# A change to a kernel

A Trainium2 kernel in raw Bass. Each change is traced through the code before it is run; then its result is given, and at the end why.

## The inputs

From the reference program:

~~~python
D_MODEL = 1024
BATCH = 1
SEQ = 512
DEPTH = 1
CHUNK = 64
EPS = 1e-6
D_RNN = 1024
RNN_BLOCKS = 8
RNN_BW = D_RNN // RNN_BLOCKS
CONV_W = 4
RG_C = 8.0
GLA_HEADS = 4
GLA_DK = 128
GLA_DV = 256
GLA_RANK = 16
GLA_TAU = 16.0
N_EXPERTS = 128
TOP_K = 8
D_EXPERT = 256
D_SHARED = 256
ROUTED_SCALE = 2.5
MOE_BLOCK = 64
IN_SPLITS = (D_RNN, D_RNN, GLA_HEADS * GLA_DK, GLA_HEADS * GLA_DK, GLA_HEADS * GLA_DV, GLA_HEADS * GLA_DV, GLA_RANK, D_MODEL, D_MODEL)
N_IN = 2 * D_RNN + 2 * GLA_HEADS * GLA_DK + 2 * GLA_HEADS * GLA_DV + GLA_RANK + 2 * D_MODEL
kernel_name = 'hybrid_rglru_gla_moe_adaln_encoder'
_drawn_inputs = setup_inputs
def setup_inputs(seed: int = 0) -> dict:
    key = jax.random.key(seed)
    ks = jax.random.split(key, 32)
    L, D = DEPTH, D_MODEL
    def nrm(k, shape, scale):
        return jax.random.normal(k, shape, jnp.float32) * scale
    def gain(k, shape):
        return 1.0 + 0.02 * jax.random.normal(k, shape, jnp.float32)
    a_pow = jax.random.uniform(ks[12], (L, D_RNN), jnp.float32, minval=0.9, maxval=0.999)
    a0 = a_pow ** (1.0 / RG_C)
    rg_lambda = jnp.log(a0) - jnp.log1p(-a0)
    return {
        'x': nrm(ks[0], (BATCH, SEQ, D), 1.0),
        'c': nrm(ks[1], (BATCH, D), 1.0),
        'ada_w': nrm(ks[2], (L, D, 6 * D), 0.5 * D ** -0.5),
        'ada_b': nrm(ks[3], (L, 6 * D), 0.02),
        'norm1_g': gain(ks[4], (L, D)),
        'w_in': nrm(ks[5], (L, D, N_IN), D ** -0.5),
        'conv_w': nrm(ks[6], (L, CONV_W, D_RNN), CONV_W ** -0.5),
        'conv_b': nrm(ks[7], (L, D_RNN), 0.02),
        'rg_wa': nrm(ks[8], (L, RNN_BLOCKS, RNN_BW, RNN_BW), RNN_BW ** -0.5),
        'rg_ba': nrm(ks[9], (L, D_RNN), 0.02),
        'rg_wx': nrm(ks[10], (L, RNN_BLOCKS, RNN_BW, RNN_BW), RNN_BW ** -0.5),
        'rg_bx': nrm(ks[11], (L, D_RNN), 0.02),
        'rg_lambda': rg_lambda,
        'gla_w_up': nrm(ks[13], (L, GLA_RANK, GLA_HEADS * GLA_DK), GLA_RANK ** -0.5),
        'gla_b_up': nrm(ks[14], (L, GLA_HEADS * GLA_DK), 0.02),
        'gla_norm_g': gain(ks[15], (L, GLA_HEADS, GLA_DV)),
        'w_branch_a': nrm(ks[16], (L, D_RNN, D), D_RNN ** -0.5),
        'w_branch_b': nrm(ks[17], (L, GLA_HEADS * GLA_DV, D), (GLA_HEADS * GLA_DV) ** -0.5),
        'w_out': nrm(ks[18], (L, D, D), D ** -0.5),
        'norm2_g': gain(ks[19], (L, D)),
        'router_w': nrm(ks[20], (L, D, N_EXPERTS), D ** -0.5),
        'router_b': nrm(ks[21], (L, N_EXPERTS), 0.01),
        'exp_w_gu': nrm(ks[22], (L, N_EXPERTS, D, 2 * D_EXPERT), D ** -0.5),
        'exp_w_down': nrm(ks[23], (L, N_EXPERTS, D_EXPERT, D), D_EXPERT ** -0.5),
        'shared_w_gu': nrm(ks[24], (L, D, 2 * D_SHARED), D ** -0.5),
        'shared_w_down': nrm(ks[25], (L, D_SHARED, D), D_SHARED ** -0.5),
        'final_g': gain(ks[26], (D,)),
    }
def setup_inputs(seed=0):
    import zlib
    import numpy as np
    out = dict(_drawn_inputs(seed))
    spreads = {}
    factors = {'norm1_g': 3.348,
     'rg_ba': 49.061,
     'rg_bx': 37.958,
     'gla_b_up': 7.915,
     'gla_norm_g': 22.325,
     'final_g': 7.63,
     'conv_b': 4.903,
     'norm2_g': 6.638,
     'router_b': 4.176}
    for name, (base, spread) in spreads.items():
        noise = np.random.default_rng([zlib.crc32(name.encode()), seed]).standard_normal(out[name].shape)
        drawn = base * np.exp(spread * noise) if base else spread * noise
        out[name] = __import__('jax').numpy.asarray(drawn.astype(out[name].dtype))
    for name, factor in factors.items():
        out[name] = (out[name] * factor).astype(out[name].dtype)
    return out
~~~

## The kernel

This version passes the check below. Parts that the changes do not touch are left out, as marked.

~~~python
from contextlib import ExitStack
import concourse.bass as bass
from concourse import mybir
ALU = mybir.AluOpType
ACT = mybir.ActivationFunctionType
F32 = mybir.dt.float32
F32R = mybir.dt.float32r
BF16 = mybir.dt.bfloat16
U32 = mybir.dt.uint32
AX_X = mybir.AxisListType.X
P = 128
T = 512
TT = T // P
D = 1024
KT = D // P
NC = 512
CHUNK = 64
NCHUNK = T // CHUNK
HEADS = 4
DK = 128
DV = 256
# ... lines 22 to 24 left out
RG_C = 8.0
EPS = 1e-6
# ... lines 27 to 40 stand in the diff
W_RX, W_RG, W_Q, W_K, W_V, W_OG, W_LR, W_GA, W_GB = 0, 1024, 2048, 2560, 3072, 4096, 5120, 5136, 6160
ADA_AFTER = {("yb", 0): (4, 5), ("ga", 0): (6,), ("ya", 0): (7,), ("ga", 1): (8, 9), ("out", 0): (10, 11)}
PIECES = 4
PK = KT // PIECES
# ... lines 45 to 86 left out
def layer_program(nc, x, c, ada_w, ada_b, norm1_g, w_in, conv_w, conv_b, rg_wa, rg_ba, rg_wx, rg_bx,
# ... lines 88 to 90 left out
    J = {name: n for n, (name, _) in enumerate(jobs)}
    emptied_by = [engine for _, engine in jobs]
    emptied_n = [emptied_by[:n + 1].count(emptied_by[n]) for n in range(len(jobs))]
    with ExitStack() as ctx:
        def sb(name, shape, dt=F32, where=ctx):
            return where.enter_context(nc.sbuf_tensor(name, shape, dt))
        def sem(name):
            return ctx.enter_context(nc.semaphore(name))
        psum = ctx.enter_context(nc.psum_tensor("psum", [P, BANKS, NC], F32))
        u2_dram = nc.dram_tensor("u2_rows", (T, D), F32, kind="Internal").ap()
        slot_dram = nc.dram_tensor("expert_rows", (TT * TILE_SLOTS + 2, D), F32, kind="Internal").ap()
# ... lines 102 to 106 left out
        iota_row = sb("iota_row", [P, P])
        block_start = sb("block_start", [P, TABLE])
# ... lines 109 to 111 left out
        rstd = sb("rstd", [P, 8])
        mods = sb("mods", [P, 8, NC])
# ... lines 114 to 124 stand in the diff
        scale_w = sb("scale_w", [P, 2, KT, NC], F32, scale_place)
        scale_place.close()
        w_hi = sb("w_hi", [P, SPLITS, PK, NC], F32R, mix)
        w_lo = sb("w_lo", [P, SPLITS, PK, NC], F32R, mix)
# ... lines 129 to 163 left out
        later = sb("later", [P, P], F32, mix)
        in_chunk = sb("in_chunk", [P, 2], F32, mix)
        state = tmp_tok[:, :, :].rearrange("p s (h v) -> p s h v", h=HEADS)
# ... lines 167 to 192 stand in the diff
        sel = sb("sel", [P, TT, E], F32, moe)
        slot = sb("slot", [P, TT, E], F32, moe)
        mask = sb("mask", [P, TT, E], F32, moe)
# ... lines 196 to 215 stand in the diff
        xg_more = router[:].rearrange("p k e -> p (k e)"), mods[:, 0:2].rearrange("p a n -> p (a n)")
# ... lines 217 to 227 stand in the diff
        dve_emptied = sem("dve_emptied")
        act_own = sem("act_own")
# ... lines 230 to 273 left out
        u2_out = [sem(f"u2_out{s}") for s in range(2)]
        fg_in = sem("fg_in")
# ... lines 276 to 284 left out
        rel_ready = sem("rel_ready")
        pick_ready = sem("pick_ready")
        idx_psum = sem("idx_psum")
        idx_ready = sem("idx_ready")
# ... lines 289 to 301 stand in the diff
        hT_ready = sem("hT_ready")
        y_psum = sem("y_psum")
# ... lines 304 to 310 stand in the diff
        w_ready = sem("w_ready")
# ... lines 312 to 314 left out
        slots_in = [[sem(f"slots_in{t}_{g}") for g in range(SUM_GROUPS)] for t in range(TT)]
# ... lines 316 to 318 left out
        def bank(name):
            return psum[:, J[name] % BANKS, :]
        def wait_job(eng, name):
            eng.wait_ge(job_done, J[name] + 1)
        def wait_emptied(eng, name):
            n = J[name]
            eng.wait_ge(act_emptied if emptied_by[n] == "act" else dve_emptied, emptied_n[n])
# ... lines 326 to 331 left out
            def settle(self):
                self.eng.wait_ge(self.s, self.n)
# ... lines 334 to 359 left out
        def split_hi(act, name, pieces=range(PIECES)):
# ... lines 361 to 370 left out
        def split_lo(dve, name, pieces=range(PIECES)):
            for p in pieces:
                at = place_of(name, p)
                dve.wait_ge(hi_ready, PIECES * S[name] + p + 1)
                dve.tensor_tensor(w_lo[:, at], raw(p), w_hi[:, at].bitcast(F32), ALU.subtract).then_inc(pieces_done, 1)
        expert_gu = exp_w_gu[0].rearrange("e (p k) f -> e p k f", k=KT)
        expert_dn = exp_w_down[0].rearrange("e (p j) n -> e p j n", j=2)
        slot_rows = [slot_dram[t * TILE_SLOTS:t * TILE_SLOTS + P * TOP_K].rearrange("(p r) d -> p r d", r=TOP_K) for t in range(TT)]
# ... lines 379 to 387 stand in the diff
        IDX = J["table"] % BANKS
        X0, GU, HT, Y0 = [(IDX + n) % BANKS for n in BANK_STEPS]
        moe_bank = lambda n: psum[:, n, :]
        def live_blocks(eng, ask=True):
            live_n = eng.value_load(live_count[0:1, 0:1], min_val=1, max_val=MOE_BLOCKS)
            with eng.Fori(0, SPANS) as span:
                with eng.If(live_n > span * (SPAN * UNROLL)):
                    with eng.Fori(0, SPAN) as group:
                        i = span * SPAN + group
                        for s in range(UNROLL):
                            b = i * UNROLL + s
                            if not ask:
                                yield i, s, b
                                continue
                            with eng.If(live_n > b):
                                yield i, s, b
                    eng.nop()
        block = ctx.enter_context(nc.Block())
        @block.sync
        def _(sp):
# ... lines 408 to 422 left out
            for n, (name, src) in enumerate(chunks):
                for p in range(PIECES):
                    if n:
                        sp.wait_ge(pieces_done, PIECES * (n - 1) + p + 1)
                    else:
# ... lines 428 to 474 stand in the diff
                if t == 3:
# ... lines 476 to 483 left out
        def _(pool):
            count = Own(pool, pool_own)
            def own(ins):
                count(ins)
                count.settle()
# ... lines 489 to 500 left out
            own(pool.affine_select(ident[:], ident[:], [[-1, P]], ALU.not_equal, 1.0, base=0, channel_multiplier=1))
            own(pool.affine_select(later[:], later[:], [[-1, P]], ALU.is_gt, 0.0, base=0, channel_multiplier=1))
            own(pool.affine_select(tri[:], tri[:], [[1, P]], ALU.is_gt, 0.0, base=0, channel_multiplier=-1))
# ... lines 504 to 510 stand in the diff
            pool.memset(wlr_lo.bitcast(F32), 0.0).then_inc(lr_zero, 1)
            wait_job(pool, ("out", 1, TT - 1))
            pool.memset(xg[:], 0.0).then_inc(xg_zero, 1)
            own(pool.iota(tok_cols[:, :, 0:1], [[0, TT], [0, 1]], base=0, channel_multiplier=1, allow_small_or_imprecise_dtypes=True))
            own(pool.iota(tok_cols[:, :, 1:2], [[P, TT], [0, 1]], base=-NO_ROW, channel_multiplier=0, allow_small_or_imprecise_dtypes=True))
            pool.nop().then_inc(xg_zero, 1)
# ... lines 517 to 535 left out
            def step(n):
                if not isinstance(n, int) or n > 0:
                    pool.wait_ge(step_done, n)
                pool.tensor_tensor(step_word[:], ones[0:1, 0:1], ones[0:1, 0:1], ALU.mult).then_inc(step_done, 1)
            def gather(n, s, at):
                pool.wait_ge(idx_ready, n + 1)
                step(at)
                pool.indirect_dma_start(rows_of(s), None, u2_dram, bass.IndirectOffsetOnAxis(row_idx[:, s], 0),
                                        bounds_check=T - 1, oob_is_err=False).then_inc(gathered[s], 16)
# ... lines 545 to 553 stand in the diff
                pool.indirect_dma_start(slot_dram, bass.IndirectOffsetOnAxis(add_idx[:, s % 2], 0), y_rows[:, s % 2], None,
                                        bounds_check=TT * TILE_SLOTS - 1, oob_is_err=False).then_inc(scattered[s % 2], 16)
        @block.scalar
        def _(act):
# ... lines 558 to 757 left out
            keep_turned(2)
# ... lines 759 to 814 stand in the diff
                act.activation(y_rows[:, s % 2], psum[:, Y0:Y0 + 2, :].rearrange("p g n -> p (g n)"), ACT.Copy, scale=row_w[:, s % 2:s % 2 + 1]).then_inc(y_ready, 1)
            for t in range(TT):
                act.wait_ge(h2_res, t + 1)
                act.activation(tmp_tok[:, 0], x_tok[:, t], ACT.Square, accum_out=stat[:, t:t + 1]).then_inc(sums3, 1)
                act.wait_ge(sums3, t + 1)
                act.activation(rstd[:, t:t + 1], stat[:, t:t + 1], ACT.Sqrt, bias=eps[:], scale=1.0 / D).then_inc(roots3, 1)
        @block.vector
        def _(dve):
# ... lines 823 to 1114 left out
            def shared_up(j):
                wait_job(dve, ("sgu", 2 * j + 1))
                wait_emptied(dve, ("sgu", 2 * j))
                tt(shT[:, j], sgate[:, j], bank(("sgu", 2 * j + 1)), ALU.mult).then_inc(dve_emptied, 1)
# ... lines 1119 to 1124 left out
            own.settle()
            ts(w_sum[:], w_sum[:], ROUTED_SCALE, None, ALU.mult).then_inc(w_part, 1)
# ... lines 1127 to 1135 stand in the diff
            dve.tensor_copy(slot[:].rearrange("p t e -> p (t e)"), bank("pos")).then_inc(dve_emptied, 1)
# ... lines 1137 to 1242 stand in the diff
                stt(row_w[:, s % 2:s % 2 + 1], got[:, s, 2:3], got[:, s, 3:4], got[:, s, 4:5], ALU.add, ALU.add).then_inc(w_ready, 1)
                dve.wait_ge(scattered[s % 2], (2 * i + s // 2) * 16 + 16)
                stt(add_idx[:, s % 2], row_idx[:, s], float(TOP_K), got[:, s, 5:6], ALU.mult, ALU.add).then_inc(add_ready, 1)
# ... lines 1246 to 1256 stand in the diff
                own.settle()
                stt(x_tok[:, t], x_tok[:, t], rstd[:, t:t + 1], row_a[:], ALU.mult, ALU.mult).then_inc(out_ready, 1)
            dve.wait_ge(fg_in, 16)
            for t in range(TT):
                rows = slots_of(t)
# ... lines 1262 to 1279 left out
        def _(pe):
# ... lines 1281 to 1439 left out
            def shared_product(t, ks):
                at = (t // 2 + 2 * (t % 2)) * P
                if ks[0] == 0:
# ... lines 1443 to 1450 stand in the diff
                wait_emptied(pe, ("u2T", t, 1))
                for k in range(KT):
                    mm = pe.matmul(bank("router")[:, t * E:(t + 1) * E], u2T[:, k, t * P:(t + 1) * P], router[:, k], start=(k == 0), stop=(k == KT - 1))
# ... lines 1454 to 1471 left out
            for t in range(TT):
                for i in range(t + 1):
                    mm = pe.matmul(bank("pos")[:, t * E:(t + 1) * E], tri[:] if i == t else ones_b[:], mask_b[:, i], start=(i == 0), stop=(i == t))
# ... lines 1475 to 1478 left out
            product("bstart_row", lambda k: nb_rep[:], lambda k: tri[:], dst=bank("bstart_row")[:, 0:E], tiles=1)
            shared_product(0, range(6, KT - 1))
            pe.wait_ge(over_ready, 1)
            product("table", lambda k: ones_b[:, 0:1], lambda k: over[:], dst=bank("table")[0:1, 0:TABLE], tiles=1)
# ... lines 1483 to 1493 stand in the diff
                if not isinstance(n, int) or n:
                    pe.wait_ge(xT_ready, n)
# ... lines 1496 to 1513 stand in the diff
            shared_product(2, range(3))
            find(1)
# ... lines 1516 to 1519 left out
            wait_emptied(pe, "bstart_row")
            turn_rows(0, 0, 16)
            shared_product(3, range(7))
# ... lines 1523 to 1549 stand in the diff
            pe.wait_ge(xT_ready, live_n + 2)
            pe.wait_ge(idx_ready, live_n + AHEAD)
            pe.wait_ge(h_ready, live_n + 1)
            pe.wait_ge(dve_emptied, emptied_by.count("dve"))
# ... lines 1554 to 1572 left out
def kernel(**inputs):
# ... lines 1574 to 1579 left out
    for name in _INS:
        a = _np.ascontiguousarray(inputs[name])
        arrays[f"in_{name}"] = a
        args.append(nc.dram_tensor(f"in_{name}", a.shape, _mybir.dt.from_np(a.dtype), kind="ExternalInput").ap())
# ... lines 1584 to 1587 left out
~~~

## The check

Each version is built for the chip and then run in the instruction-level simulator with its race detector on. The run must end, and the outputs must be finite and agree with the reference within bounds. A version can fail by a data race, a semaphore race, a deadlock, NaN or inf, wrong values, a read of memory that it has not written, or a refusal by the build. The simulator fills memory that was never written with NaN and refuses most reads of bytes that still belong to an earlier tile.

## Change 1, to the kernel above

~~~diff
--- before.py
+++ after.py
@@ -27,14 +27,19 @@
 E = 128
 TOP_K = 8
 DE = 256
-MOE_BLOCKS = (T * TOP_K - E) // P + E
+STREAMS = 2
+W = P // STREAMS
+PARTS = (T * TOP_K - E) // W + E
+MOE_BLOCKS = -(-PARTS // STREAMS)
 UNROLL, SPAN = 4, 4
 SPANS = -(-MOE_BLOCKS // (UNROLL * SPAN))
 AHEAD = 4
+STEPS = SPANS * SPAN * UNROLL + 2 * UNROLL
+STAGES = 3
 BANK_STEPS = 5, 7, 1, 2
 TILE_SLOTS = P * TOP_K + TOP_K
 NO_ROW = 2 * T
-TABLE = SPANS * SPAN * UNROLL + 2 * UNROLL
+TABLE = STREAMS * STEPS
 SUM_GROUPS = 4
 ROUTED_SCALE = 2.5
 BANKS = 8
@@ -114,11 +119,8 @@
         g2_row = mods[:, 6:8, :].rearrange("p a b -> p (a b)")
         row_a = sb("row_a", [P, D])
         tmp_tok = sb("tmp_tok", [P, 2, D])
-        ring_place = ExitStack()
-        ring = sb("ring", [P, 2, KT, NC], F32, ring_place)
-        ring_place.close()
-        gu_hi = sb("gu_hi", [P, 2, KT, 2 * DE], F32R)
         mix = ExitStack()
+        ring = sb("ring", [P, 2, KT, NC], F32, mix)
         uT_hi = sb("uT_hi", [P, KT, T], F32R, mix)
         uT_lo = sb("uT_lo", [P, KT, T], F32R, mix)
         scale_place = ExitStack()
@@ -167,26 +169,23 @@
         CW, CB, BA, BX, LAM, GN, AB, N1, CC = 0, 32, 40, 48, 56, 64, 72, 88, 96
         mix.close()
         moe = ExitStack()
-        lo_place = ExitStack()
-        slots_b = sb("slots_b", [P, TOP_K, D], F32, lo_place)
-        lo_place.close()
-        gu_lo = sb("gu_lo", [P, 2, KT, 2 * DE], F32R, moe)
-        raw_second = slots_b[:, TOP_K // 2:].rearrange("p k (a n) -> p (k a) n", a=2)
-        raw_place = ExitStack()
-        slots_c = sb("slots_c", [P, TOP_K, D], F32, raw_place)
-        raw_place.close()
-        gu_raw = sb("gu_raw", [P, KT, 2 * DE], F32, moe)
-        w_dn = sb("w_dn", [P, 3, 2, D], F32, moe)
+        slots_place = ExitStack()
+        slots = sb("slots", [P, 3, TOP_K, D], F32, slots_place)
+        slots_place.close()
+        stage = sb("stage", [P, STAGES, 6, D], F32, moe)
+        w_now = sb("w_now", [P, STREAMS, 6, D], F32, moe)
+        gu_part = lambda q, k: w_now[:, q, k // 2, (k % 2) * NC:(k % 2 + 1) * NC]
+        dn_part = lambda q, j, g: w_now[:, q, 4 + j, g * NC:(g + 1) * NC]
         u2T = ring[:, 1]
-        sgu_w = w_dn[:, 1:3].rearrange("p o j (a n) -> p (o j a) n", a=2)
-        xT_hi = sb("xT_hi", [P, 2, KT, P], F32R, moe)
-        xT_lo = sb("xT_lo", [P, 2, KT, P], F32R, moe)
+        sgu_w = ring[:, 0]
+        xT = sb("xT", [P, 2, KT, P], F32, moe)
+        square = xT[:, 0].rearrange("p k n -> p (k n)")
+        w_left = xT[:, 1, 0:TT]
         xg = sb("xg", [P, 2, D], F32, moe)
+        sdown_w = xg
         y_rows = tmp_tok
-        w_left = slots_b[:, TOP_K // 2, 0:TT * E].rearrange("p (t e) -> p t e", t=TT)
-        shT = sb("shT", [P, 2, T], F32, moe)
-        sdown_w = sb("sdown_w", [P, 2, D], F32, moe)
-        square = sdown_w[:, 0]
+        shT = mods[:, 4:6]
+        rows = sb("rows", [P, D], F32, moe)
         router = sb("router", [P, KT, E], F32, moe)
         bias_row = sb("bias_row", [P, E], F32, moe)
         scores = sb("scores", [P, TT, E], F32, moe)
@@ -196,20 +195,19 @@
         mask_b = sb("mask_b", [P, TT, E], BF16, moe)
         top8 = sb("top8", [P, TT, TOP_K], F32, moe)
         w3 = sb("w3", [P, 4, TT, E], BF16, moe)
-        n_col = sb("n_col", [P, 8], F32, moe)
+        n_col = sb("n_col", [P, 16], F32, moe)
         nb_rep = sb("nb_rep", [P, P], BF16, moe)
         over = sb("over", [P, TABLE], BF16, moe)
-        expert_of = mods[0:1, 2, 0:TABLE].bitcast(U32)
-        live_of = mods[0:1, 3, 0:TABLE].bitcast(U32)
+        step_expert = mods[0:1, 2, 0:TABLE].bitcast(U32)
+        step_load = mods[0:1, 2, 256:256 + TABLE].bitcast(U32)
+        step_loads = mods[0:1, 3, 0:TABLE].bitcast(U32)
         pick = scores[:, 0:2].bitcast(BF16).rearrange("p a (b n) -> p (a b) n", b=2)
-        pick_cols = sb("pick_cols", [P, TT, 6], BF16, moe)
+        pick_cols = sb("pick_cols", [P, TT, STREAMS, 6], BF16, moe)
         tok_cols = sb("tok_cols", [P, TT, 2], F32, moe)
         w_sum = sb("w_sum", [P, TT], F32, moe)
         got = sb("got", [P, UNROLL, 8], F32, moe)
-        rel = sb("rel", [P, TT, 1], F32, moe)
+        rel = sb("rel", [P, TT, STREAMS], F32, moe)
         row_idx = sb("row_idx", [P, UNROLL, 1], U32, moe)
-        order_of = mods[0:1, 4, 0:TABLE].bitcast(U32)
-        fresh_of = mods[0:1, 5, 0:TABLE].bitcast(U32)
         add_idx = sb("add_idx", [P, 2, 1], U32, moe)
         live_count = sb("live_count", [1, 1], U32, moe)
         row_w = sb("row_w", [P, 2], F32, moe)
@@ -217,11 +215,12 @@
         gate_h = sel[:, 0:2].rearrange("p a n -> p (a n)")
         h_tok = sel[:, 2:4].rearrange("p a n -> p (a n)")
         hT = mask[:, 0:2]
-        live_row = square[0:1, 0:TABLE]
-        expert_row = square[0:1, 256:512]
-        fresh_row = square[0:1, 512:768]
-        sgate = sdown_w[:, 1].rearrange("p (j n) -> p j n", j=2)
-        slots_a = ring[:].rearrange("p r (s a) n -> p (r s) (a n)", a=2)
+        live_row = rows[0:1, 0:TABLE]
+        expert_row = rows[0:1, 256:256 + TABLE]
+        fresh_row = rows[0:1, 512:512 + TABLE]
+        turn_row = rows[0:1, 768:768 + TABLE]
+        by_step = lambda row, q: row[:, 0:TABLE].rearrange("o (n q) -> o q n", q=STREAMS)[:, q]
+        sgate = tmp_tok[:, 0].rearrange("p (j n) -> p j n", j=2)
         moe.close()
         job_done = sem("job_done")
         act_emptied = sem("act_emptied")
@@ -289,13 +288,13 @@
         gathered = [sem(f"gathered{s}") for s in range(UNROLL)]
         xT_psum = sem("xT_psum")
         xT_ready = sem("xT_ready")
-        xT_hi_ready = sem("xT_hi_ready")
-        gu_in = [sem(f"gu_in{p}") for p in range(PIECES)]
-        second_in = [sem(f"second_in{p}") for p in range(PIECES)]
-        gu_hi_ready = sem("gu_hi_ready")
-        gu_split = sem("gu_split")
-        w_loaded = [sem(f"w_loaded{s}") for s in range(UNROLL)]
-        gu_done = sem("gu_done")
+        first_gu = [[sem(f"first_gu{q}_{g}") for g in range(2)] for q in range(STREAMS)]
+        first_dn = [sem(f"first_dn{q}") for q in range(STREAMS)]
+        gu_in = [sem(f"gu_in{g}") for g in range(2)]
+        dn_in = sem("dn_in")
+        gu_moved = [sem(f"gu_moved{g}") for g in range(2)]
+        dn_moved = sem("dn_moved")
+        gu_used = sem("gu_used")
         silu_done = sem("silu_done")
         h_ready = sem("h_ready")
         hT_psum = sem("hT_psum")
@@ -304,7 +303,6 @@
         y_ready = sem("y_ready")
         scattered = [sem(f"scattered{s}") for s in range(2)]
         found = sem("found")
-        sgu_used = sem("sgu_used")
         w_part = sem("w_part")
         w_done = sem("w_done")
         first_ready = sem("first_ready")
@@ -379,9 +377,9 @@
         def rows_of(s):
             return (xg[:, 0], xg[:, 1], *xg_more)[s % UNROLL]
         def slots_of(t):
-            return (slots_a, slots_b, slots_c)[t % 3]
-        def gu_of(w, order, p):
-            return w[:, bass.ds(order % 2, 1), PK * p:PK * p + PK].rearrange("p o k f -> p (o k) f")
+            return slots[:, t % 3]
+        def staged(load, first, n):
+            return stage[:, bass.ds((load + 1) % STAGES, 1), first:first + n].rearrange("p o a n -> p (o a) n")
         x_rows = x[0].rearrange("(t p) d -> p t d", p=P)
         SMALL = 1 + 2 * TT
         VECS = 9
@@ -428,47 +426,50 @@
                         sp.wait_ge(row_sum, 1)
                     sp.dma_start(raw(p), src[:, PK * p:PK * p + PK]).then_inc(piece_in[p], 16)
             sp.wait_ge(pieces_done, PIECES * len(chunks))
-            wait_job(sp, ("out", 1, TT - 1))
             sp.dma_start(sgu_w, k_major(shared_w_gu[0])).then_inc(shared_in[0], 16)
             wait_emptied(sp, ("out", 1, TT - 1))
-            def load_piece(e, p, to=gu_raw, landed=gu_in):
-                sp.dma_start(to[:, PK * p:PK * p + PK], expert_gu[bass.ds(e, 1), :, PK * p:PK * p + PK].rearrange("o p k f -> p (o k) f")).then_inc(landed[p], 16)
+            def gu_half(e, g):
+                return expert_gu[bass.ds(e, 1), :, 4 * g:4 * g + 4].rearrange("o p k f -> p (o k f)")
+            def dn_whole(e):
+                return expert_dn[bass.ds(e, 1)].rearrange("o p j n -> p (o j n)")
             sp.wait_ge(first_ready, 1)
-            first = sp.value_load(expert_of[0:1, 0:1], min_val=0, max_val=E - 1)
-            for p in range(PIECES):
-                load_piece(first, p)
-            sp.dma_start(w_dn[:, 0], expert_dn[bass.ds(first, 1)].rearrange("o p j n -> p (o j) n")).then_inc(w_loaded[0], 16)
+            experts = []
+            for q in range(STREAMS):
+                if q == 1:
+                    sp.wait_ge(first_ready, 2)
+                experts.append(sp.value_load(step_expert[0:1, q:q + 1], min_val=0, max_val=E - 1))
+                for g in range(2):
+                    sp.dma_start(w_now[:, q, 2 * g:2 * g + 2].rearrange("p a n -> p (a n)"), gu_half(experts[q], g)).then_inc(first_gu[q][g], 16)
+            for q in range(STREAMS):
+                sp.dma_start(w_now[:, q, 4:6].rearrange("p a n -> p (a n)"), dn_whole(experts[q])).then_inc(first_dn[q], 16)
+            for g in range(2):
+                sp.nop().then_inc(gu_in[g], 16)
+            sp.nop().then_inc(dn_in, 16)
             sp.wait_ge(tables_ready, 1)
-            def load_gu(b):
-                fresh = sp.value_load(fresh_of[0:1, bass.ds(b, 1)], min_val=0, max_val=1)
-                with sp.If(fresh > 0):
-                    e = sp.value_load(expert_of[0:1, bass.ds(b, 1)], min_val=0, max_val=E - 1)
-                    order = sp.value_load(order_of[0:1, bass.ds(b, 1)], min_val=0, max_val=E)
-                    for p in range(PIECES):
-                        sp.wait_ge(gu_split, order * PIECES + p + 1)
-                        load_piece(e, p)
-            def load_down(b, s):
-                with sp.If(live_n > b):
-                    e = sp.value_load(expert_of[0:1, bass.ds(b, 1)], min_val=0, max_val=E - 1)
-                    fresh = sp.value_load(fresh_of[0:1, bass.ds(b, 1)], min_val=0, max_val=1)
-                    order = sp.value_load(order_of[0:1, bass.ds(b, 1)], min_val=0, max_val=E)
-                    sp.wait_ge(y_psum, b + 1)
-                    sp.dma_start(w_dn[:, bass.ds(order % 3, 1)].rearrange("p o j n -> p (o j) n"), expert_dn[bass.ds(e, 1)].rearrange("o p j n -> p (o j) n"),
-                                 cond=fresh > 0, bounds_check="skip_entire_dma").then_inc(w_loaded[s], 16)
-            fresh = sp.value_load(fresh_of[0:1, 1:2], min_val=0, max_val=1)
-            with sp.If(fresh > 0):
-                second = sp.value_load(expert_of[0:1, 1:2], min_val=0, max_val=E - 1)
-                for p in range(PIECES):
-                    load_piece(second, p, raw_second, second_in)
+            def load(n, q):
+                turn = sp.value_load(step_load[0:1, bass.ds(STREAMS * n + q, 1)], min_val=0, max_val=TABLE)
+                with sp.If(turn > 0):
+                    e = sp.value_load(step_expert[0:1, bass.ds(STREAMS * n + q, 1)], min_val=0, max_val=E - 1)
+                    for g in range(2):
+                        sp.wait_ge(gu_in[g], turn * 16)
+                        sp.wait_ge(gu_moved[g], turn)
+                        sp.dma_start(staged(turn, 2 * g, 2).rearrange("p a n -> p (a n)"), gu_half(e, g)).then_inc(gu_in[g], 16)
+                    sp.wait_ge(dn_in, turn * 16)
+                    sp.wait_ge(dn_moved, turn)
+                    sp.dma_start(staged(turn, 4, 2).rearrange("p a n -> p (a n)"), dn_whole(e)).then_inc(dn_in, 16)
+            load(1, 0)
+            wait_job(sp, ("sgu", TT - 1))
+            for q in range(1, STREAMS):
+                load(1, q)
+            for i, s, b in live_blocks(sp, ask=False):
+                for q in range(STREAMS):
+                    load(b + 2, q)
             live_n = sp.value_load(live_count[0:1, 0:1], min_val=1, max_val=MOE_BLOCKS)
-            load_gu(2)
-            wait_job(sp, ("sgu", TT - 1))
-            load_down(1, 1)
-            for i, s, b in live_blocks(sp, ask=False):
-                load_gu(b + 3)
-                load_down(b + 2, (s + 2) % UNROLL)
+            sp.wait_ge(xT_psum, live_n + 2)
+            for s in range(UNROLL):
+                sp.wait_ge(gathered[s], (live_n + AHEAD - 1 - s) // UNROLL * 16 + 16)
+            sp.dma_start(row_a[:], final_g.rearrange("(o d) -> o d", o=1).broadcast_to([P, D])).then_inc(fg_in, 16)
             sp.dma_start(sdown_w[:], shared_w_down[0].rearrange("(j p) n -> p j n", p=P)).then_inc(shared_in[1], 16)
-            live_n = sp.value_load(live_count[0:1, 0:1], min_val=1, max_val=MOE_BLOCKS)
             sp.wait_ge(scattered[0], (live_n + 1) // 2 * 16 + 16)
             sp.wait_ge(scattered[1], live_n // 2 * 16 + 16)
             for t in range(TT):
@@ -504,7 +505,7 @@
             own(pool.memset(in_chunk[0:CHUNK, 0:1], 1.0))
             own(pool.memset(in_chunk[CHUNK:P, 1:2], 1.0))
             own(pool.iota(iota_row[:], [[1, P]], base=1, channel_multiplier=0, allow_small_or_imprecise_dtypes=True))
-            own(pool.iota(block_start[:], [[P, TABLE]], base=0, channel_multiplier=0, allow_small_or_imprecise_dtypes=True))
+            own(pool.iota(block_start[:], [[W, TABLE]], base=0, channel_multiplier=0, allow_small_or_imprecise_dtypes=True))
             own(pool.memset(later[CHUNK:P, 0:CHUNK], 0.0))
             pool.nop().then_inc(consts_ready, 1)
             pool.wait_ge(row_sum, 3)
@@ -545,9 +546,17 @@
             for n in range(AHEAD):
                 gather(n, n, n)
             pool.wait_ge(tables_ready, 1)
+            def move_down(n):
+                pool.wait_ge(y_psum, n + 3)
+                for q in range(STREAMS):
+                    turn = pool.value_load(step_load[0:1, bass.ds(STREAMS * n + q, 1)], min_val=0, max_val=TABLE)
+                    with pool.If(turn > 0):
+                        pool.wait_ge(dn_in, turn * 16 + 16)
+                        pool.tensor_copy(w_now[:, q, 4:6], staged(turn, 4, 2)).then_inc(dn_moved, 1)
             for i, s, b in live_blocks(pool):
                 pool.wait_ge(xT_psum, b + 1)
                 gather(b + AHEAD, s, 2 * b + AHEAD)
+                move_down(b + 1)
                 pool.wait_ge(y_ready, b + 3)
                 pool.wait_ge(add_ready, b + 1)
                 step(2 * b + AHEAD + 1)
@@ -759,56 +768,39 @@
             keep_turned(3)
             wait_job(act, "router")
             act.activation(scores[:].rearrange("p t e -> p (t e)"), bank("router"), ACT.Sigmoid).then_inc(act_emptied, 1)
-            act.dma_start(row_a[:], final_g.rearrange("(o d) -> o d", o=1).broadcast_to([P, D])).then_inc(fg_in, 16)
             def shared_gate(j):
                 wait_job(act, ("sgu", 2 * j))
                 act.activation(sgate[:, j], bank(("sgu", 2 * j)), ACT.Silu).then_inc(act_emptied, 1)
+            act.wait_ge(u2_out[0], 32)
             shared_gate(0)
-            def rows_hi(n, s):
+            def rows_turned(n, s):
                 act.wait_ge(xT_psum, n + 1)
-                act.activation(xT_hi[:, s % 2].rearrange("p k n -> p (k n)"), psum[:, X0:X0 + 2, :].rearrange("p g n -> p (g n)"), ACT.Copy).then_inc(xT_hi_ready, 1)
-            def first_hi(pieces):
-                for p in pieces:
-                    act.wait_ge(gu_in[p], 16)
-                    act.activation(gu_hi[:, 0, PK * p:PK * p + PK], gu_raw[:, PK * p:PK * p + PK], ACT.Copy).then_inc(gu_hi_ready, 1)
-            def second_hi():
-                fresh = act.value_load(fresh_of[0:1, 1:2], min_val=0, max_val=1)
-                with act.If(fresh > 0):
-                    for p in range(PIECES):
-                        if p < PIECES - 1:
-                            act.wait_ge(sgu_used, p + 1)
-                        else:
-                            wait_job(act, ("sgu", TT - 1))
-                        act.wait_ge(second_in[p], 16)
-                        act.nop().then_inc(gu_in[p], 16)
-                        act.activation(gu_hi[:, 1, PK * p:PK * p + PK], raw_second[:, PK * p:PK * p + PK], ACT.Copy).then_inc(gu_hi_ready, 1)
-            def expert_hi(n, pieces):
-                fresh = act.value_load(fresh_of[0:1, bass.ds(n, 1)], min_val=0, max_val=1)
-                with act.If(fresh > 0):
-                    order = act.value_load(order_of[0:1, bass.ds(n, 1)], min_val=0, max_val=E)
-                    for p in pieces:
-                        act.wait_ge(gu_in[p], order * 16 + 16)
-                        act.activation(gu_of(gu_hi, order, p), gu_raw[:, PK * p:PK * p + PK], ACT.Copy).then_inc(gu_hi_ready, 1)
+                act.activation(xT[:, s % 2].rearrange("p k n -> p (k n)"), psum[:, X0:X0 + 2, :].rearrange("p g n -> p (g n)"), ACT.Copy).then_inc(xT_ready, 1)
+            def move_second(n):
+                act.wait_ge(gu_used, 2 * n)
+                for q in range(STREAMS):
+                    turn = act.value_load(step_load[0:1, bass.ds(STREAMS * n + q, 1)], min_val=0, max_val=TABLE)
+                    with act.If(turn > 0):
+                        act.wait_ge(gu_in[1], turn * 16 + 16)
+                        act.activation(w_now[:, q, 2:4], staged(turn, 2, 2), ACT.Copy).then_inc(gu_moved[1], 1)
             def silu(n):
-                act.wait_ge(gu_done, n + 1)
+                act.wait_ge(gu_used, 2 * n + 2)
                 if not isinstance(n, int) or n:
                     act.wait_ge(h_ready, n)
                 act.activation(gate_h, moe_bank(GU)[:, 0:DE], ACT.Silu).then_inc(silu_done, 1)
             act.nop().then_inc(y_ready, 2)
-            first_hi(range(PIECES))
-            rows_hi(0, 0)
+            rows_turned(0, 0)
             shared_gate(1)
+            rows_turned(1, 1)
             act.wait_ge(tables_ready, 1)
-            second_hi()
-            rows_hi(1, 1)
             silu(0)
+            move_second(1)
             for i, s, b in live_blocks(act):
-                rows_hi(b + 2, s)
+                rows_turned(b + 2, s)
                 act.wait_ge(hT_psum, b + 1)
                 act.activation(hT.rearrange("p j n -> p (j n)"), moe_bank(HT)[:, 0:2 * P], ACT.Copy).then_inc(hT_ready, 1)
-                expert_hi(b + 2, range(PIECES - 1))
                 silu(b + 1)
-                expert_hi(b + 2, (PIECES - 1,))
+                move_second(b + 2)
                 act.wait_ge(w_ready, b + 1)
                 act.wait_ge(scattered[s % 2], (2 * i + s // 2) * 16 + 16)
                 act.wait_ge(y_psum, b + 4)
@@ -1127,9 +1119,9 @@
             wait_job(dve, "count")
             dve.tensor_copy(n_col[:, 0:1], bank("count")[:, 0:1]).then_inc(dve_emptied, 1)
             wait_emptied(dve, "count")
-            own(ts(n_col[:, 4:8], block_start[:, 0:TT], n_col[:, 0:1], None, ALU.is_lt))
-            own.settle()
-            own(dve.tensor_reduce(n_col[:, 1:2], n_col[:, 4:8], AX_X, ALU.add))
+            own(ts(n_col[:, 8:16], block_start[:, 0:T // W], n_col[:, 0:1], None, ALU.is_lt))
+            own.settle()
+            own(dve.tensor_reduce(n_col[:, 1:2], n_col[:, 8:16], AX_X, ALU.add))
             own.settle()
             ts(nb_rep[:], ones_b[:], n_col[:, 1:2], None, ALU.mult).then_inc(nb_ready, 1)
             wait_job(dve, "pos")
@@ -1137,106 +1129,97 @@
             wait_job(dve, "bstart_col")
             tt(n_col[:, 3:4], bank("bstart_col")[:, 0:1], n_col[:, 1:2], ALU.add).then_inc(dve_emptied, 1)
             wait_emptied(dve, "bstart_col")
-            own(ts(n_col[:, 3:4], n_col[:, 3:4], float(P), None, ALU.mult))
+            own(ts(n_col[:, 3:4], n_col[:, 3:4], float(W), None, ALU.mult))
             own.settle()
             wait_job(dve, "bstart_row")
-            ts(sel[:, 0], bank("bstart_row")[:, 0:E], float(P), 1.0, ALU.mult, ALU.add).then_inc(dve_emptied, 1)
+            ts(sel[:, 0], bank("bstart_row")[:, 0:E], float(W), 1.0, ALU.mult, ALU.add).then_inc(dve_emptied, 1)
             wait_emptied(dve, "bstart_row")
             ts(over[:], block_start[:], n_col[:, 3:4], None, ALU.is_ge).then_inc(over_ready, 1)
             own(dve.tensor_tensor_scan(w3[:, 3].rearrange("p t e -> p (t e)"), mask_b[:].rearrange("p t e -> p (t e)"),
                                        mask_b[:].rearrange("p t e -> p (t e)"), -1.0, ALU.add, ALU.bypass))
             wait_job(dve, "table")
-            own(ts(expert_row[:, 0:TABLE], bank("table")[0:1, 0:TABLE], float(E - 1), None, ALU.min))
-            own.settle()
-            own(dve.tensor_copy(expert_of, expert_row[:, 0:TABLE]))
+            own(ts(expert_row, bank("table")[0:1, 0:TABLE], float(E - 1), None, ALU.min))
+            ts(live_row, bank("table")[0:1, 0:TABLE], float(E), None, ALU.is_lt).then_inc(dve_emptied, 1)
+            own.settle()
+            wait_emptied(dve, "table")
+            own(dve.tensor_copy(by_step(step_expert, 0), expert_row[:, 0:STEPS]))
+            own(dve.tensor_reduce(n_col[0:1, 2:3], live_row.rearrange("o (n q) -> o q n", q=STREAMS)[:, 0], AX_X, ALU.add))
             own.settle()
             dve.nop().then_inc(first_ready, 1)
-            dve.nop().then_inc(gu_split, PIECES)
+            own(dve.tensor_copy(live_count[:], n_col[0:1, 2:3]))
+            own.settle()
+            steps = dve.value_load(live_count[0:1, 0:1], min_val=1, max_val=MOE_BLOCKS)
+            own(dve.tensor_copy(by_step(step_expert, 1), expert_row[:, bass.ds(steps, STEPS)]))
+            own.settle()
+            dve.nop().then_inc(first_ready, 1)
             own(tt(slot[:], slot[:], sel[:, 0:1].broadcast_to([P, TT, E]), ALU.add))
             own.settle()
             own(tt(slot[:], slot[:], mask_b[:], ALU.mult))
             dve.wait_ge(xg_zero, 2)
-            own(dve.tensor_copy(pick_cols[:, :, 0:2], tok_cols[:]))
+            for q in range(STREAMS):
+                own(dve.tensor_copy(pick_cols[:, :, q, 0:2], tok_cols[:]))
             dve.wait_ge(w_done, 1)
             own.settle()
             def pick_rows(n):
-                e = dve.value_load(expert_of[0:1, bass.ds(n, 1)], min_val=0, max_val=E - 1)
+                chosen = [dve.value_load(step_expert[0:1, bass.ds(STREAMS * n + q, 1)], min_val=0, max_val=E - 1) for q in range(STREAMS)]
                 if not isinstance(n, int) or n:
                     dve.wait_ge(idx_psum, n)
-                ts(rel[:], slot[:, :, bass.ds(e, 1)], block_start[:, bass.ds(n, 1)], None, ALU.subtract).then_inc(rel_ready, 1)
-                dve.tensor_copy(pick_cols[:, :, 2:6], w3[:, :, :, bass.ds(e, 1)].rearrange("p w t o -> p t (w o)")).then_inc(pick_ready, 1)
-                dve.wait_ge(rel_ready, n + 1)
-                tt(pick, iota_row[:].unsqueeze(1).broadcast_to([P, TT, P]), rel[:].broadcast_to([P, TT, P]), ALU.is_equal).then_inc(pick_ready, 1)
+                for q in range(STREAMS):
+                    ts(rel[:, :, q:q + 1], slot[:, :, bass.ds(chosen[q], 1)], block_start[:, bass.ds(steps * q + n, 1)], None, ALU.subtract).then_inc(rel_ready, 1)
+                for q in range(STREAMS):
+                    dve.tensor_copy(pick_cols[:, :, q, 2:6], w3[:, :, :, bass.ds(chosen[q], 1)].rearrange("p w t o -> p t (w o)")).then_inc(pick_ready, 1)
+                dve.wait_ge(rel_ready, STREAMS * n + STREAMS)
+                tt(pick.rearrange("p t (q w) -> p t q w", q=STREAMS), iota_row[:, 0:W].unsqueeze(1).unsqueeze(1).broadcast_to([P, TT, STREAMS, W]),
+                   rel[:].unsqueeze(3).broadcast_to([P, TT, STREAMS, W]), ALU.is_equal).then_inc(pick_ready, 1)
             def find_rows(n, s):
                 dve.wait_ge(idx_psum, n + 1)
                 dve.tensor_copy(got[:, s, 0:6], moe_bank(IDX)[:, 0:6]).then_inc(found, 1)
                 dve.wait_ge(found, n + 1)
                 stt(row_idx[:, s], got[:, s, 0:1], float(NO_ROW), got[:, s, 1:2], ALU.add, ALU.add).then_inc(idx_ready, 1)
-            def rows_lo(n, s):
-                dve.wait_ge(xT_hi_ready, n + 1)
-                tt(xT_lo[:, s % 2].rearrange("p k n -> p (k n)"), psum[:, X0:X0 + 2, :].rearrange("p g n -> p (g n)"),
-                   xT_hi[:, s % 2].rearrange("p k n -> p (k n)").bitcast(F32), ALU.subtract).then_inc(xT_ready, 1)
-            def first_lo(pieces):
-                for p in pieces:
-                    dve.wait_ge(gu_hi_ready, p + 1)
-                    at = slice(PK * p, PK * p + PK)
-                    tt(gu_lo[:, 0, at], gu_raw[:, at], gu_hi[:, 0, at].bitcast(F32), ALU.subtract).then_inc(gu_split, 1)
-            def second_lo(pieces):
-                fresh = dve.value_load(fresh_of[0:1, 1:2], min_val=0, max_val=1)
-                with dve.If(fresh > 0):
-                    for p in pieces:
-                        dve.wait_ge(gu_hi_ready, PIECES + p + 1)
-                        at = slice(PK * p, PK * p + PK)
-                        tt(gu_lo[:, 1, at], raw_second[:, at], gu_hi[:, 1, at].bitcast(F32), ALU.subtract).then_inc(gu_split, 1)
-            def expert_lo(n, pieces):
-                fresh = dve.value_load(fresh_of[0:1, bass.ds(n, 1)], min_val=0, max_val=1)
-                with dve.If(fresh > 0):
-                    order = dve.value_load(order_of[0:1, bass.ds(n, 1)], min_val=0, max_val=E)
-                    for p in pieces:
-                        dve.wait_ge(gu_hi_ready, order * PIECES + p + 1)
-                        tt(gu_of(gu_lo, order, p), gu_raw[:, PK * p:PK * p + PK], gu_of(gu_hi, order, p).bitcast(F32), ALU.subtract).then_inc(gu_split, 1)
+            def move_first(n):
+                dve.wait_ge(gu_used, 2 * n - 1)
+                for q in range(STREAMS):
+                    turn = dve.value_load(step_load[0:1, bass.ds(STREAMS * n + q, 1)], min_val=0, max_val=TABLE)
+                    with dve.If(turn > 0):
+                        dve.wait_ge(gu_in[0], turn * 16 + 16)
+                        dve.tensor_copy(w_now[:, q, 0:2], staged(turn, 0, 2)).then_inc(gu_moved[0], 1)
             def gated_up(n):
                 dve.wait_ge(silu_done, n + 1)
                 if not isinstance(n, int) or n:
                     dve.wait_ge(hT_psum, n)
                 tt(h_tok, gate_h, moe_bank(GU)[:, DE:2 * DE], ALU.mult).then_inc(h_ready, 1)
             def tables():
-                own(ts(live_row, bank("table")[0:1, 0:TABLE], float(E), None, ALU.is_lt))
-                ts(live_of[0:1, :], bank("table")[0:1, 0:TABLE], float(E), None, ALU.is_lt).then_inc(dve_emptied, 1)
+                own(ts(n_col[0:1, 3:4], n_col[0:1, 2:3], float(W), None, ALU.mult))
+                own(tt(fresh_row[:, 1:TABLE], expert_row[:, 1:TABLE], expert_row[:, 0:TABLE - 1], ALU.not_equal))
+                own(dve.memset(fresh_row[:, 0:1], 0.0))
                 own.settle()
-                own(dve.tensor_reduce(n_col[0:1, 2:3], live_row, AX_X, ALU.add))
-                own(dve.memset(fresh_row[:, 0:1], 1.0))
-                own(tt(fresh_row[:, 1:TABLE], expert_row[:, 1:TABLE], expert_row[:, 0:TABLE - 1], ALU.not_equal))
+                own(tt(fresh_row, fresh_row, live_row, ALU.mult))
                 own.settle()
-                own(dve.tensor_copy(live_count[:], n_col[0:1, 2:3]))
-                own(tt(fresh_row[:, 0:TABLE], fresh_row[:, 0:TABLE], live_row, ALU.mult))
+                for q in range(STREAMS):
+                    own(stt(by_step(turn_row, q), block_start[0:1, 0:STEPS], n_col[0:1, 3:4], fresh_row[:, bass.ds(steps * q, STEPS)], ALU.is_lt, ALU.mult))
                 own.settle()
-                own(dve.tensor_copy(fresh_of, fresh_row[:, 0:TABLE]))
-                own(dve.tensor_tensor_scan(live_row, fresh_row[:, 0:TABLE], fresh_row[:, 0:TABLE], -1.0, ALU.add, ALU.bypass))
+                own(dve.memset(turn_row[:, 0:STREAMS], 0.0))
                 own.settle()
-                own(dve.tensor_copy(order_of, live_row))
+                own(dve.tensor_tensor_scan(live_row, turn_row, turn_row, 0.0, ALU.add, ALU.bypass))
                 own.settle()
-                wait_emptied(dve, "table")
+                own(dve.tensor_copy(step_loads, live_row))
+                own(tt(step_load, live_row, turn_row, ALU.mult))
+                own.settle()
                 dve.nop().then_inc(tables_ready, 1)
             pick_rows(0)
             find_rows(0, 0)
+            pick_rows(1)
             tables()
-            pick_rows(1)
             find_rows(1, 1)
             pick_rows(2)
-            first_lo(range(2))
             shared_up(0)
             find_rows(2, 2)
-            first_lo(range(2, PIECES))
-            rows_lo(0, 0)
             pick_rows(3)
-            second_lo(range(2))
             find_rows(3, 3)
-            rows_lo(1, 1)
-            second_lo(range(2, PIECES))
             pick_rows(AHEAD)
+            shared_up(1)
             gated_up(0)
-            shared_up(1)
+            move_first(1)
             for i, s, b in live_blocks(dve):
                 dve.wait_ge(idx_ready, b + 1)
                 dve.wait_ge(y_ready, b + 1)
@@ -1246,11 +1229,9 @@
                 dve.wait_ge(w_ready, b + 1)
                 dve.wait_ge(add_ready, b + 1)
                 find_rows(b + AHEAD, s)
-                rows_lo(b + 2, s)
                 pick_rows(b + AHEAD + 1)
-                expert_lo(b + 2, range(PIECES - 1))
                 gated_up(b + 1)
-                expert_lo(b + 2, (PIECES - 1,))
+                move_first(b + 2)
             def normed(t):
                 dve.wait_ge(roots3, t + 1)
                 own(dve.reciprocal(rstd[:, t:t + 1], rstd[:, t:t + 1]))
@@ -1443,8 +1424,6 @@
                     start_job(("sgu", t))
                 for k in ks:
                     mm = pe.matmul(bank(("sgu", t)), sgu_w[:, k, at:at + P], u2T[:, k], start=(k == 0), stop=(k == KT - 1))
-                    if t == TT - 1 and k % PK == PK - 1 and k < KT - 1:
-                        mm.then_inc(sgu_used, 1)
                 if ks[-1] == KT - 1:
                     end_job(mm)
             def route(t):
@@ -1483,11 +1462,13 @@
             shared_product(0, range(KT - 1, KT))
             shared_product(1, range(6))
             def find(n):
-                pe.wait_ge(pick_ready, 2 * n + 2)
+                pe.wait_ge(pick_ready, (STREAMS + 1) * (n + 1))
                 if not isinstance(n, int) or n:
                     pe.wait_ge(idx_ready, n)
                 for t in range(TT):
-                    mm = pe.matmul(moe_bank(IDX)[:, 0:6], pick[:, t], pick_cols[:, t], start=(t == 0), stop=(t == TT - 1))
+                    for q in range(STREAMS):
+                        at = slice(q * W, q * W + W)
+                        mm = pe.matmul(moe_bank(IDX)[at, 0:6], pick[:, t, at], pick_cols[:, t, q], start=(t == 0), stop=(t == TT - 1))
                 mm.then_inc(idx_psum, 1)
             def turn_rows(n, s, uses):
                 pe.wait_ge(gathered[s], uses)
@@ -1496,18 +1477,19 @@
                 for k in range(KT):
                     mm = pe.transpose(moe_bank(X0 + k // 4)[:, (k % 4) * P:(k % 4 + 1) * P], rows_of(s)[:, bass.ds(k, P, KT)], ident[:])
                 mm.then_inc(xT_psum, 1)
-            def gate_up(n, s, order):
-                pe.wait_ge(xT_hi_ready, n + 1)
-                pe.wait_ge(gu_hi_ready, order * PIECES + PIECES)
-                for m, (w, rows) in enumerate(((gu_hi, xT_hi), (gu_hi, xT_lo), (gu_lo, xT_hi))):
-                    if m == 1:
-                        pe.wait_ge(xT_ready, n + 1)
-                    elif m == 2:
-                        pe.wait_ge(gu_split, order * PIECES + 2 * PIECES)
-                    for k in range(KT):
-                        mm = pe.matmul(moe_bank(GU), rows[:, s % 2, k], w[:, bass.ds(order % 2, 1), k].rearrange("p o n -> p (o n)"),
-                                       start=(k == 0 and m == 0), stop=(k == KT - 1 and m == 2))
-                mm.then_inc(gu_done, 1)
+            def gate_up(n, s, loads):
+                pe.wait_ge(xT_ready, n + 1)
+                for g in range(2):
+                    if loads is None:
+                        for q in range(STREAMS):
+                            pe.wait_ge(first_gu[q][g], 16)
+                    else:
+                        pe.wait_ge(gu_moved[g], loads + STAGES)
+                    for k in range(4 * g, 4 * g + 4):
+                        for q in range(STREAMS):
+                            at = slice(q * W, q * W + W)
+                            mm = pe.matmul(moe_bank(GU)[at, :], xT[:, s % 2, k, at], gu_part(q, k), start=(k == 0), stop=(k == KT - 1))
+                    mm.then_inc(gu_used, 1)
             pe.nop().then_inc(y_psum, 3)
             find(0)
             shared_product(1, range(6, KT))
@@ -1523,27 +1505,33 @@
             turn_rows(1, 1, 16)
             shared_product(3, range(7, KT))
             find(3)
-            gate_up(0, 0, 0)
+            for g in range(2):
+                pe.nop().then_inc(gu_moved[g], STAGES)
+            pe.nop().then_inc(dn_moved, STAGES)
+            gate_up(0, 0, None)
             wait_emptied(pe, ("sgu", 1))
             wait_emptied(pe, ("sgu", 2))
             pe.wait_ge(tables_ready, 1)
+            for q in range(STREAMS):
+                pe.wait_ge(first_dn[q], 16)
             for i, s, b in live_blocks(pe):
-                order = pe.value_load(order_of[0:1, bass.ds(b, 1)], min_val=0, max_val=E)
-                after = pe.value_load(order_of[0:1, bass.ds(b + 1, 1)], min_val=0, max_val=E)
+                loads = pe.value_load(step_loads[0:1, bass.ds(STREAMS * b + STREAMS - 1, 1)], min_val=0, max_val=TABLE)
+                after = pe.value_load(step_loads[0:1, bass.ds(STREAMS * b + 2 * STREAMS - 1, 1)], min_val=0, max_val=TABLE)
                 turn_rows(b + 2, (s + 2) % UNROLL, 16 * (i + (s + 2) // UNROLL) + 16)
-                find(b + AHEAD)
                 pe.wait_ge(h_ready, b + 1)
                 for j in range(2):
                     mm = pe.transpose(moe_bank(HT)[:, j * P:(j + 1) * P], h_tok[:, bass.ds(j, P, 2)], ident[:])
                 mm.then_inc(hT_psum, 1)
+                find(b + AHEAD)
                 gate_up(b + 1, s + 1, after)
                 pe.wait_ge(hT_ready, b + 1)
-                pe.wait_ge(w_loaded[s], 16 * i + 16)
+                pe.wait_ge(dn_moved, loads + STAGES)
                 pe.wait_ge(y_ready, b + 2)
                 for g in range(2):
                     for j in range(2):
-                        mm = pe.matmul(moe_bank(Y0 + g), hT[:, j], w_dn[:, bass.ds(order % 3, 1), j, g * NC:(g + 1) * NC].rearrange("p o n -> p (o n)"),
-                                       start=(j == 0), stop=(j == 1))
+                        for q in range(STREAMS):
+                            at = slice(q * W, q * W + W)
+                            mm = pe.matmul(moe_bank(Y0 + g)[at, :], hT[:, j, at], dn_part(q, j, g), start=(j == 0), stop=(j == 1))
                 mm.then_inc(y_psum, 1)
             live_n = pe.value_load(live_count[0:1, 0:1], min_val=1, max_val=MOE_BLOCKS)
             pe.wait_ge(y_ready, live_n + 2)
~~~

### Trace

1. The diff in order.
- Constants: `W=64`, `STREAMS=2`, `PARTS=(4096-128)//64+128=190`, `MOE_BLOCKS=95`, `SPANS=6`, `STEPS=104`, `TABLE=208`.
- SBUF: `ring` moves into `mix`; `stage`, `w_now`, `xT` and `rows` are new; `sdown_w` lies on `xg`, `sgate` on `tmp_tok[:, 0]`, `shT` on `mods[:, 4:6]`, `sgu_w` on `ring[:, 0]`.
- Semaphores: `first_gu`, `first_dn`, `gu_in`, `dn_in`, `gu_moved`, `dn_moved` and `gu_used` replace the split set.
- SP: first loads, staged loads, late `row_a` and `sdown_w`.
- Pool: `block_start` step, `move_down`.
- ACT: `rows_turned`, `move_second`. DVE: tables per stream, `pick_rows`, `move_first`.
- PE: `find`, `gate_up` and down products in two 64-column halves.

2. Layout, from the start of `ring`. New: `stage` 3·24K = 0–72K, `w_now` 72–120K, `xT` 120–128K, `xg` 128–136K, `rows` 136–140K, `router` from 140K. Old: `gu_hi` 0–32K, `gu_lo` to 64K, `gu_raw` to 80K, `w_dn` to 104K, two xT to 120K, `xg` to 128K, `shT` to 132K, `sdown_w` to 140K, `router` from 140K. So `router` keeps its address, and its unseen load is undisturbed. `square` moves from 132K to 120K. Whether it meets a live `mix` tensor depends on `SPLITS` and lines left out; this stays open. Later small tiles grow by a few hundred bytes; the full total cannot be formed.

3. Does `stage` overwrite `sgu_w` or `u2T` (0–32K) while PE reads them? `load(1, 0)` can only have turn 1, placed in `(1+1)%3 = 2`, 48–72K. Turn 2 goes to stage 0, but `wait_job(sp, ("sgu", TT - 1))` stands before `load(1, 1)`. No overlap.

4. Was the removed `wait_job(sp, ("out", ...))` needed? It guarded `w_dn`. `sgu_w` now sits in the raw ring, and `pieces_done` at its full count says each raw piece was read by DVE, for the split pieces after `hi_ready` from ACT. The wait on out's emptying still stands before the expert loads.

5. Tables. `live_row` even entries sum to ceil(parts/2) = steps. With 151 parts, steps is 76; stream 1 takes parts 76–151, the last dead. A dead part is clamped to expert 127, and its slots minus 64·151 are at most 0, so no `iota_row` value matches. `got` is 0, `row_idx` 1024 is above 511 and `add_idx` 8192 is above 4127, so both DMAs skip it. `ds(steps, STEPS)` reaches 199 of 208; `block_start` at `steps*q+n` reaches 195. `mods` offset 256+208 fits 512, and `rows` 768+208 fits 1024.

6. Turns. `turn_row` keeps fresh entries with j below steps, zeroes step 0 in both streams, and the scan counts in issue order step by step. `step_load` is the ordinal or 0, `step_loads` the running count. PE reads index 2b+1 for step b and 2b+3 for step b+1, matching. Each operand is settled: `own.settle()` stands after the `n_col[0:1, 3:4]` write, after `fresh_row`, after each stage, and `wait_emptied(dve, "table")` covers `live_row`.

7. Does `find(0)` destroy the table bank before it is read? Both DVE reads of `bank("table")` now finish before `pick_rows(0)`, whose third `pick_ready` increment `find(0)` needs. This closes.

8. Staging counts. PE gives `gu_moved` and `dn_moved` 3 each. Turn k reuses the place of turn k−3, and `wait_ge(gu_moved[g], turn)` means k−3 moves are done. Could a DVE move and the PE nop satisfy one wait interchangeably? `move_first(1)` waits `gu_used` 1, which comes from `gate_up(0)` after the nops, so increments are ordered. `gu_in` starts at 16; turn k waits 16k and its reader 16k+16, so only one load per semaphore is in flight.

9. Weight reuse. `move_first(n)` waits `gu_used` 2n−1: n=1 gives 1, the first half of `gate_up(0)`; b=5 moves step 7 at 13, the first half of step 6. `move_second(n)` waits 2n. `k//2` puts k 0–3 in places 0–1 and 4–7 in 2–3, matching the halves. `move_down(n)` waits `y_psum` n+3, the finished product of step n−1.

10. Is there a cycle? PE trip b needs `gathered` for b+2 (Pool trip b−2), `h_ready` b+1 (DVE trip b−1), `find(b+4)` picks from DVE trip b−1, moves of b+1 from DVE and ACT trip b−1, and `dn_moved` for b from Pool trip b−1, itself after y(b−1). SP may hold at dn turn k for the move of k−3; with two turns per step that belongs two steps earlier, done before `gate_up` needs k+1. Last trip b=live−1: `move_first` waits 2·live+1, which `gate_up(live)` supplies; later turns are 0. Before the loop, SP's wait for the nops after `find(3)` depends only on DVE picks, ACT and gathers, none of which needs the staged load. No cycle.

11. PE halves. Outputs start at partition 0 or 64 with 64 columns. The Trainium skill's PSUM page says `first_mm` clears the bank only on the quadrants written, so interleaved groups in `GU`, `IDX` and Y0 do not clear each other. Each output has 512 columns at most; fp32 operands agree. `pick_ready` rises 3 per find, matching `(STREAMS + 1) * (n + 1)`. The pick operands have three free dims, and `rel` is settled through `rel_ready` 2n+2.

12. `xT[:, s % 2]` for b+2: ACT waits for `turn_rows(b+2)`, issued after `gate_up(b)` on PE, and matmuls complete in program order. The square and `w_left` uses precede it.

13. Aliases. `sgate` waits `u2_out[0]` 32 and `sgu` 0, which consumed all turned rows. `y_rows` slot 0 is written after `w_ready` 1, behind `shared_up(1)` on DVE's FIFO. `shT` is written after `tables()`; the old code already overwrote row 0 of `mods[:, 4:6]` there. `sdown_w` on `xg` waits `xT_psum` live+2 and every gather: with live 76 there are 80 gathers in four slots, 20 each, and for slot 0 (79)//4·16+16 = 320. `row_a` loads later, before `fg_in`'s reader. `slots` over `stage` and `w_now` follows both `scattered` waits.

14. SP reads `step_expert[0:1, 0:1]` while DVE writes the odd words; the bytes are disjoint.

15. Forecast: no fault follows from the printed lines. The riskiest access is the staged DMA over `ring`, closed by the `("sgu", TT - 1)` wait. The moved `square` and the total space remain small unknowns. A pass is expected.

Verdict before the run: it passes the check (chance of passing: 80 in 100).

### Result

The version passed the check. It also gave the right result on a Trainium2 chip.

## Why change 1 passed

A near version produced NaN or inf:

~~~text
NonfiniteError: expert_rows has 171008 nan elements, 65.234375%
~~~

From that version to this one:

~~~diff
--- before.py
+++ after.py
@@ -506,5 +506,5 @@
             own(pool.memset(in_chunk[CHUNK:P, 1:2], 1.0))
             own(pool.iota(iota_row[:], [[1, P]], base=1, channel_multiplier=0, allow_small_or_imprecise_dtypes=True))
-            own(pool.iota(block_start[:], [[P, TABLE]], base=0, channel_multiplier=0, allow_small_or_imprecise_dtypes=True))
+            own(pool.iota(block_start[:], [[W, TABLE]], base=0, channel_multiplier=0, allow_small_or_imprecise_dtypes=True))
             own(pool.memset(later[CHUNK:P, 0:CHUNK], 0.0))
             pool.nop().then_inc(consts_ready, 1)
~~~

The riskiest point is that a part has 64 rows in several places that must agree. `block_start` holds the part origins, and the iota step `[[W, TABLE]]` makes entry j equal 64·j. Part counts (`block_start[:, 0:T // W]`), part ends (`float(W)`), `over`, the live test in `turn_row` and `rel` all use that scale.

In the near version only the iota step differs: entry j is 128·j, while `n_col[:, 3:4]` and `sel[:, 0]` still multiply by 64. The count becomes the number of 128-row blocks. `over` compares 128·j with 64·end, so the table runs past the experts in about half the entries. `live_count` shrinks, and parts with odd start indices are never selected. Rows past 64 of a part have no matching `iota_row[:, 0:W]` value. Their slots are never scattered.

The message fits. 171008 is 167 rows of 1024, and 65.234375% makes the total 262144, or 256 rows. That is likely one summing group of 128 tokens by 2 slots. The rows never written still hold the simulator's NaN. The rule that unwritten memory is NaN comes from the check's statement; the agreement of origins comes from the code. The passing version also ran right on a chip; the near version has no chip run.

The trace in hindsight. Step 5 decided it by using origins of 64·151, but it never quoted the iota step that makes them so; step 1 only listed it.

Step 5, "`block_start` at `steps*q+n` reaches 195": the highest pick is n = 94+5 = 99, so the highest index is 95+99 = 194. Its "reaches 199" is likewise index 198; both fit 208.

Step 10, "that belongs two steps earlier": with two turns per step, turn 2n−3 belongs to step n−1, one step earlier; only turn 2n−4 is two earlier. The move of step n−1 needs the product of step n−2 and no later one, so no cycle follows.

Steps 2, 4 and 13 leaned on left-out lines. The run settles the open doubts on total space, the moved `square` and the aliases for the tested input.

To carry over. When a block size is changed, check that the table of block origins, the count of blocks per expert, the scaled ends and the pick width all use the new size.
